# A change to a kernel

A Trainium2 kernel in raw Bass. Each change is traced through the code before it is run; then its result is given, and at the end why.

## The inputs

From the reference program:

~~~python
D_MODEL = 1024
BATCH = 1
SEQ = 512
DEPTH = 2
N_A_LAYERS = DEPTH // 2
N_B_LAYERS = DEPTH - N_A_LAYERS
HG_HEADS = 8
HG_DIM = D_MODEL // HG_HEADS
HG_CHUNK = 32
SW_Q_HEADS = 16
SW_KV_HEADS = 4
SW_HEAD_DIM = D_MODEL // SW_Q_HEADS
SW_GROUP = SW_Q_HEADS // SW_KV_HEADS
SW_WINDOW = 128
REL_BUCKETS = 32
REL_MAX_DIST = 128
FFN_DIM = 2816
CONV_WIDTH = 3
ALPHA = (2.0 * DEPTH) ** 0.25
BETA = (8.0 * DEPTH) ** -0.25
LN_EPS = 1e-5
RMS_EPS = 1e-6
DEPTH_2 = 1
HEAD_DIM = 64
MIX_WIDTH = D_MODEL
POOL_WIDTH = MIX_WIDTH // 4
POOL_GROUPS = 4
POOL_GROUP_DIM = POOL_WIDTH // POOL_GROUPS
POOL_WINDOWS = (2, 4, 8, 16)
FOX_WIDTH = MIX_WIDTH // 2
FOX_HEADS = FOX_WIDTH // HEAD_DIM
MEM_HEADS = 4
MEM_WIDTH = MEM_HEADS * HEAD_DIM
N_MEM = 256
Q_BLOCK = 128
EPS = 1e-6
SPLIT_SIZES = (POOL_WIDTH, POOL_WIDTH, FOX_WIDTH, FOX_WIDTH, FOX_WIDTH, FOX_HEADS, FOX_WIDTH, MEM_WIDTH, MEM_WIDTH)
IN_WIDTH = sum(SPLIT_SIZES)
_drawn_inputs = setup_inputs
def setup_inputs(seed=0):
    out = dict(first_inputs(seed))
    for name, value in second_inputs(seed + 1).items():
        if name != "x":
            out[name + "_2"] = value
    return out
def setup_inputs(seed=0):
    import zlib
    import numpy as np
    out = dict(_drawn_inputs(seed))
    spreads = {}
    factors = {'hgrn_lb_logits': 4.292,
     'hgrn_gnorm_w': 8.0,
     'swa_sinks': 8.0,
     'rel_bias': 4.137,
     'ffn_conv_b': 8.0,
     'norm_g_2': 6.59,
     'pool_scale_2': 8.0,
     'fox_q_g_2': 8.0,
     'fox_k_g_2': 8.0,
     'mem_norm_g_2': 8.0,
     'mem_q_g_2': 8.0,
     'mem_k_g_2': 8.0}
    for name, (base, spread) in spreads.items():
        noise = np.random.default_rng([zlib.crc32(name.encode()), seed]).standard_normal(out[name].shape)
        drawn = base * np.exp(spread * noise) if base else spread * noise
        out[name] = __import__('jax').numpy.asarray(drawn.astype(out[name].dtype))
    for name, factor in factors.items():
        out[name] = (out[name] * factor).astype(out[name].dtype)
    return out
~~~

## The kernel

This version passes the check below. Parts that the changes do not touch are left out, as marked.

~~~python
from contextlib import ExitStack
import numpy as np
import concourse.bass as bass
from concourse import mybir
F32 = mybir.dt.float32
F32R = mybir.dt.float32r
U32 = mybir.dt.uint32
ALU = mybir.AluOpType
ACT = mybir.ActivationFunctionType
AX_X = mybir.AxisListType.X
P = 128
D = 1024
KB = D // P
T = 512
TT = T // P
FFN = 2816
FB = FFN // P
# ... lines 18 to 30 left out
NUDGE = 48
# ... lines 32 to 61 left out
def build(nc, stream, x_t, mem_t, params, consts, masks, sinks, rel_in, w_pool, out):
# ... lines 63 to 67 left out
    with ExitStack() as ctx:
        def sb(name, shape, dt=F32, scope=ctx):
            return scope.enter_context(nc.sbuf_tensor(name, shape, dt))
        def sem(name):
            return ctx.enter_context(nc.semaphore(name))
# ... lines 73 to 76 left out
        with ExitStack() as s:
            KK1, BB1, QQ1 = (sb(n, [P, 2, T], F32, s) for n in ("KK1", "BB1", "QQ1"))
            VV1 = sb("VV1", [P, TT, 2 * P], F32, s)
# ... lines 80 to 119 left out
            sb("OH_TAIL", [P, 2 * T + P], F32, s)
            sb("OL_HEAD", [P, 4, T], F32, s)
            PS = sb("PS", [P, 2, T], F32, s)
        with ExitStack() as s:
            REL = sb("REL", [BUCKETS, SWH + 2 * P], F32, s)
            ROWS = sb("ROWS", [SWH, 2 * P], F32, s)
        with ExitStack() as s:
            OHX = sb("OH", [P, KB * T + NUDGE], F32R, s)
            sb("OH_GAP", [P, P - NUDGE], F32, s)
            OLX = sb("OL", [P, KB * T + NUDGE], F32R, s)
            sb("OL_GAP", [P, 32], F32, s)
            with ExitStack() as s1:
                E1, E2, KK0, BB0, EB, QQ0, QI, KD = (
                    sb(n, [P, 2, T], F32, s1) for n in ("E1", "E2", "KK0", "BB0", "EB", "QQ0", "QI", "KD"))
                DD = sb("DD", [P, 2, 2, T], F32, s1)
                QT = sb("QT", [P, 2, 2, T], F32, s1)
                KT_ = sb("KT_", [P, 2, 2, T], F32, s1)
                SS = sb("SS", [P, 2, TT, P], F32, s1)
                VV0 = sb("VV0", [P, TT, 2 * P], F32, s1)
                KK, BB, QQ, VV = (KK0, KK1), (BB0, BB1), (QQ0, QQ1), (VV0, VV1)
            with ExitStack() as s1:
                BIAS = sb("BIAS", [P, SWH, P], F32, s1)
                sb("BIAS_GAP", [P, SWH, P], F32, s1)
                KT = sb("KT", [P, 2, T], F32, s1)
                VT = sb("VT", [P, TT, 2 * P], F32, s1)
# ... lines 145 to 151 stand in the diff
                MS = sb("MS", [P, KB, MEM], F32, s1)
            with ExitStack() as s1:
                WH3 = sb("WH3", [P, 2048], F32R, s1)
                with ExitStack() as s2:
                    RAW3 = sb("RAW3", [P, 2048], F32, s2)
                WL3 = sb("WL3", [P, 2048], F32R, s1)
                sb("NEXT_GAP", [P, 24 * 256], F32, s1)
                WH2 = sb("WH2", [P, 2048], F32R, s1)
                with ExitStack() as s2:
                    RAW2 = sb("RAW2", [P, 2048], F32, s2)
                WL2 = sb("WL2", [P, 2048], F32R, s1)
            with ExitStack() as s1:
                FBC = sb("FBC", [P, 2, 2, T], F32, s1)
                QMN = sb("QMN", [P, 2, T], F32, s1)
                KM = sb("KM", [P, 2, MEM], F32, s1)
                VM = sb("VM", [P, 2, MEM], F32, s1)
                QKN = sb("QKN", [P, 2, 2, T], F32, s1)
                VF = sb("VF", [P, TT, T], F32, s1)
                SG = sb("SG", [P, 6, T], F32, s1)
                PL2 = sb("PL2", [P, 3, 2, T], F32, s1)
                PT2 = sb("PT2", [P, 2, 2, T], F32, s1)
                FG_ = SG[0:8, 2:6]
            with ExitStack() as s1:
                sb("FBC_GAP", [P, 2, 2, T], F32, s1)
                PD = sb("PD", [P, 2, T], F32, s1)
# ... lines 177 to 183 left out
        with ExitStack() as s:
            GHX = sb("GH", [P, FB * T + NUDGE], F32R, s)
            sb("GH_GAP", [P, P - NUDGE], F32, s)
            GLX = sb("GL", [P, FB * T + NUDGE + P], F32R, s)
# ... lines 188 to 205 left out
        OH, OL, GH, GL = plain_rows(OHX, KB), plain_rows(OLX, KB), plain_rows(GHX, FB), plain_rows(GLX, FB)
        OHN, OLN, GHN, GLN = nudged_rows(OHX, KB), nudged_rows(OLX, KB), nudged_rows(GHX, FB), nudged_rows(GLX, FB, NUDGE + P)
        bank = [ctx.enter_context(nc.psum_tensor(f"pair{i}", [P, 2, T], F32)) for i in range(4)]
        def bk(i):
            return bank[i // 2][:, i % 2]
        PIECES = ((0,), (1,), (2, 3), (4, 5), (6, 7))
        w_loaded = [sem("w_loaded0"), sem("w_loaded1")]
        e_loaded = [sem("e_loaded0"), sem("e_loaded1")]
        e_hi, e_lo = sem("e_hi"), sem("e_lo")
        w_hi, w_lo, hg_lo, w_used = sem("w_hi"), sem("w_lo"), sem("hg_lo"), sem("w_used")
        consts_in, rel_loaded, mem_loaded = sem("consts_in"), sem("rel_loaded"), sem("mem_loaded")
        x_loaded = [sem(f"x_loaded{q}") for q in range(len(PIECES))]
        first_loaded = [sem(f"first_loaded{q}") for q in range(len(PIECES) - 1)] + [w_loaded[0]]
        first_hi, first_lo, x_high, par_in = sem("first_hi"), sem("first_lo"), sem("x_high"), sem("par_in")
        x_back, inv_loaded = sem("x_back"), sem("inv_loaded")
        a_ready, ah_ready, o_ready, g_ready = sem("a_ready"), sem("ah_ready"), sem("o_ready"), sem("g_ready")
        m_ready, mh_ready = sem("m_ready"), sem("mh_ready")
        rel_mm, rows_made, rows_stored, bias_loaded = (sem(n) for n in ("rel_mm", "rows_made", "rows_stored", "bias_loaded"))
        lb_shifted, lb_exp = sem("lb_shifted"), sem("lb_exp")
        f_sig, fg_made, lf_made, b_made, q_made, gate_made = (
            sem(n) for n in ("f_sig", "fg_made", "lf_made", "b_made", "q_made", "gate_made"))
        eb_exp, kd_shifted, kd_exp, kd_made = (sem(n) for n in ("eb_exp", "kd_shifted", "kd_exp", "kd_made"))
        level_shifted, level_exp, level_made, level_mm, level_picked = (
            sem(n) for n in ("level_shifted", "level_exp", "level_made", "level_mm", "level_picked"))
        v_copied = sem("v_copied")
        kd_turned, kd_copied, kv_mm, state_made, o_mm, o_squared, o_summed, o_rstd, o_free = (
            sem(n) for n in ("kd_turned", "kd_copied", "kv_mm", "state_made", "o_mm", "o_squared", "o_summed", "o_rstd", "o_free"))
        r_done, y_ready, y_squared, y_summed, var_made, rstd_made, normed = (
            sem(n) for n in ("r_done", "y_ready", "y_squared", "y_summed", "var_made", "rstd_made", "normed"))
        y_added, y2_added = sem("y_added"), sem("y2_added")
        h_squared, h_summed, h_rstd, t_made = (sem(n) for n in ("h_squared", "h_summed", "h_rstd", "t_made"))
        m_squared, m_added, m_summed, m_rstd, tm_made = (sem(n) for n in ("m_squared", "m_added", "m_summed", "m_rstd", "tm_made"))
        u_read, a_silu = sem("u_read"), sem("a_silu")
# ... lines 239 to 245 stand in the diff
        z_taken, z_abs, z_exp, f_made, f_stored = (sem(n) for n in ("z_taken", "z_abs", "z_exp", "f_made", "f_stored"))
        f_bcast = [sem("f_bcast0"), sem("f_bcast1")]
        pooled, pool_mm = sem("pooled"), sem("pool_mm")
        out_ready, stored = sem("out_ready"), sem("stored")
        def wcols(slot):
            return (WH[slot][:, :].rearrange("p (k c) -> p k c", k=8), WL[slot][:, :].rearrange("p (k c) -> p k c", k=8))
        def wrows(slot):
            return (WH[slot][:, :].rearrange("p (k c) -> p k c", k=2), WL[slot][:, :].rearrange("p (k c) -> p k c", k=2))
        def halves(ap, m):
            return ap.rearrange("p h (n w m) -> p (h n) w m", w=2, m=m)
        SW_UNITS = [("sw", b, (2 * h, 2 * h + 1)) for b in range(8) for h in range(2)]
        SQ_CHUNK = (N_KV + 1, N_KV + 3, N_KV + 4, N_KV + 5)
        SV_CHUNK = N_KV + 2
        SO_BANK = (6, 7, 0, 1, 2, 3, 4, 5)
        LAST_UNITS = [("mem", b, (2 * h, 2 * h + 1)) for b in range(2) for h in range(2)] + \
                     [("fox", j, (n,)) for j in range(4) for n in range(TT)]
        V_BANK = (4, 5, 6, 7)
        QK_CHUNK = (N_QK0, N_GM + 1, N_GM + 3, N_GM + 5)
        E_CHUNK = (N_GM + 2, N_GM + 4, N_GM + 6, N_GM + 7)
        OUT_PAIR = (3, 1, 0, 2)
        OUT_BANK = (6, 7, 0, 1, 2, 3, 5, 4)
        DOWN_BANK = (4, 5, 6, 7, 0, 1, 2, 3)
        U_LAST = len(SW_UNITS)
        def keys_in(unit):
            return 2 * P if unit[0] == "mem" else (unit[2][0] + 1) * P
# ... lines 271 to 290 left out
        LN_LAST = (N_HO + 3, N_D0 + 10, N_SO + 3, N_D1 + 10)
# ... lines 292 to 306 left out
        def _(sp):
# ... lines 308 to 357 left out
            sp.wait_ge(pv_mm, 16)
# ... lines 359 to 375 left out
        def _(pool):
            def split_cols(n, raw, w, skip):
                pool.wait_ge(w_hi, hi_done(n, skip))
                for q in range(4):
                    part = slice(512 * q, 512 * q + 512)
                    pool.tensor_tensor(WL[w][:, part], RAW[raw][:, part], WH[w][:, part].bitcast(F32),
                                       ALU.subtract).then_inc(w_lo, 1)
            def split_rows(n, raw, w, skip):
# ... lines 384 to 386 left out
                for q in range(4):
                    part = slice(256 * q, 256 * q + 256)
                    pool.tensor_tensor(wl[:, :, part], raw[:, :, part], wh[:, :, part].bitcast(F32),
                                       ALU.subtract).then_inc(w_lo, 1)
# ... lines 391 to 407 left out
        def _(pe):
# ... lines 409 to 436 left out
            def tok_chunk(n, slot, outs, c0, c1, xh, xl, last=True, mid=None, ts=None):
                ts = ts or range(len(outs))
                wh, wl = wcols(slot)
                for t in ts:
                    if mid and t == 2:
                        mid()
                    for k in range(KB):
                        if t == 0 and k % 2 == 0:
                            lo_ready(n, k // 2)
                        mm = three(outs[t], xh[:, k, t * P:t * P + P], xl[:, k, t * P:t * P + P],
                                   wh[:, k, c0:c1], wl[:, k, c0:c1], k == 0, k == KB - 1)
# ... lines 448 to 519 left out
            def next_chunks(idx):
                c0 = LN_LAST[idx] + 1
                ks = [2 * p + c for p in LN_PAIRS[idx] for c in range(2)]
                banks = {c0 + c: tuple(bk(2 * pair + m) for m in range(2)) for c, pair in enumerate(LN_NEXT[idx])}
                def part(n, half, places):
                    wh, wl = wcols(slot(n))
                    ts = cols_of(half)
                    for i in places:
# ... lines 528 to 530 left out
                        if (half, i) == (0, 0):
                            pe.wait_ge(y_ready, 8 * idx + 6 + n - c0)
# ... lines 533 to 539 left out
                for places in ((0, 1), (2, 3)):
                    part(c0, 0, places)
                    part(c0 + 1, 0, places)
# ... lines 543 to 546 left out
                part(c0, 0, range(4, 8))
                part(c0 + 1, 0, range(4, 8))
                for places in ((0, 1), (2, 3), range(4, 8)):
                    part(c0, 1, places)
                    part(c0 + 1, 1, places)
            def hgrn(it, last):
                kk, bb, qq, vv = KK[it % 2], BB[it % 2], QQ[it % 2], VV[it % 2]
                pair_a, pair_b = bank[2], bank[3]
                def level(lv):
# ... lines 556 to 559 left out
                    for h in range(2):
                        for c in range(TT):
# ... lines 562 to 571 left out
                def turn_kd():
                    pe.wait_ge(kd_made, it + 1)
                    pe.wait_ge(level_picked, 8 * it + 1)
                    for h in range(2):
                        for c in range(TT - 1):
                            mm = pe.transpose(pair_b[:, h, c * P:c * P + P], KD[:, h, c * P:c * P + P], con["ident"])
                    mm.then_inc(kd_turned, 1)
                def chunk_states():
# ... lines 580 to 582 left out
                    for h in range(2):
                        for c in range(TT - 1):
# ... lines 585 to 587 left out
                def outputs():
                    pe.wait_ge(state_made, it + 1)
                    pe.wait_ge(level_picked, 8 * it + 8)
                    for h in range(2):
                        for c in range(TT):
# ... lines 593 to 620 left out
                def mixed(j, m):
# ... lines 622 to 626 left out
                    row_chunk(N_HO + j, (N_HO + j) % 2, j, OH, OL, j == 0, False, ms=(m,))
# ... lines 628 to 688 left out
            def values(it, ts):
                n = HG_V[it]
                outs = [bk(2 + i // 2)[:, 256 * (i % 2):256 * (i % 2) + 256] for i in range(TT)]
# ... lines 692 to 701 left out
            def mix_rest():
                pe.wait_ge(o_rstd, 4)
                pe.wait_ge(o_free, 4)
                for j in range(2):
                    pe.wait_ge(o_ready, 2 * j + 2)
                    row_chunk(N_HO + j, (N_HO + j) % 2, j, OH, OL, j == 0, False, ms=range(4, 8))
                last_rows(0, OHN, OLN)
# ... lines 709 to 748 left out
            def sw_piece(c, piece):
                if piece == 0 and c == 1:
                    pe.wait_ge(v_copied_sw, 1)
                n = SQ_CHUNK[c]
                col_chunk(n, slot(n), (bk(6), bk(7)), AH, AL, ks=(2 * piece, 2 * piece + 1))
            def sw_value(t):
                outs = [bk(6 + i // 2)[:, 256 * (i % 2):256 * (i % 2) + 256] for i in range(TT)]
                tok_chunk(SV_CHUNK, slot(SV_CHUNK), outs, 0, 256, AH, AL, ts=(t,))
            def sw_mixed(j, ms):
                row_chunk(N_SO + j, slot(N_SO + j), j, OH, OL, j == 0, False, ms=ms, at=SO_BANK)
            def sw_score(i):
                _, b, tiles = SW_UNITS[i]
                if i == 0:
                    pe.wait_ge(k_copied, 1)
                if i % 4 == 0:
                    pe.wait_ge(qb_copied, i // 4 + 1)
                if i:
                    pe.wait_ge(s_taken, i)
                for t, n in enumerate(tiles):
                    nk = min(n + 1, 2)
                    for x in range(2):
                        mm = pe.matmul(bk(x)[:, 256 * t + (2 - nk) * P:256 * t + 256],
                                       QB[64 * x:64 * x + 64, b, n * P:n * P + P],
                                       KT[64 * x:64 * x + 64, b // 4, (n + 1 - nk) * P:(n + 1) * P], start=True, stop=True)
                mm.then_inc(s_mm, 1)
            def sw_turn(i):
# ... lines 775 to 786 stand in the diff
                    nk = min(n + 1, 2)
                    for x in range(2):
# ... lines 789 to 795 stand in the diff
            sw_value(0)
            sw_score(0)
            sw_value(1)
            sw_value(2)
            sw_score(1)
            sw_value(3)
            sw_piece(1, 0)
            for u in range(16):
                if u + 2 < 16:
                    sw_score(u + 2)
                if u == 0:
                    pe.wait_ge(qb_copied, 1)
                if u == 1:
                    sw_piece(1, 3)
                if u in (3, 4, 5, 7, 8, 9):
                    sw_half(2 + u // 6, (u - 2) % 4, 0)
                    sw_half(2 + u // 6, (u - 2) % 4, 1)
                if u == 11:
                    sw_mixed(0, (0,))
                if u == 12:
                    sw_mixed(0, (1,))
                if u == 13:
                    pe.wait_ge(o_ready, 12)
                    sw_mixed(1, (0,))
                if u == 14:
                    sw_mixed(1, (1,))
                if u == 15:
                    pe.wait_ge(l_ready, 16)
                    sw_mixed(0, (2, 3))
                sw_turn(u)
                if u == 0:
                    sw_piece(1, 1)
                    sw_piece(1, 2)
                if u == 1:
                    pe.wait_ge(v_copied_sw, 1)
                if u:
                    sw_weigh(u - 1)
                if u in (2, 6):
                    sw_half(2 + u // 6, 0, 0)
                    sw_half(2 + u // 6, 0, 1)
                if u == 10:
# ... lines 837 to 842 stand in the diff
            sw_mixed(0, (6, 7))
            sw_mixed(1, (2, 3, 4, 5, 6, 7))
            last_rows(2, OHN, OLN)
            next_chunks(2)
            ffn(1, N_F1, N_D1)
            def rms_sums(half):
                ts = cols_of(half)
                for i, p in enumerate(LN_PAIRS[3]):
                    pe.wait_ge(h_squared, 4 * half + i + 1)
                    for c in range(2):
                        mm = pe.matmul(bk(6 + half)[:, ts], con["mean"], SQ2[:, half, i, c], start=i == 0 and c == 0, stop=i == 3 and c == 1)
                mm.then_inc(h_summed, 1)
            def head_sum(i):
                pe.wait_ge(n_squared, i + 1)
                pe.matmul(bk(5), con["mean64"], SQH[:, :], start=True, stop=True).then_inc(n_summed, 1)
            def half(n, m):
                wh, wl = wcols(slot(n))
                for k in range(KB):
                    if m == 0 and k % 2 == 0:
                        lo_ready(n, k // 2)
                    mm = three(bk(6 + m), wh[:, k, m * P:m * P + P], wl[:, k, m * P:m * P + P], AH[:, k], AL[:, k], k == 0, k == KB - 1)
                mm.then_inc(w_used if m else half_mm, 1)
            def query_key(j, m):
                if j == 0:
                    pe.wait_ge(fox_v, 2)
# ... lines 868 to 876 left out
            def value(part, t):
# ... lines 878 to 887 left out
                if t == TT - 1:
# ... lines 889 to 909 left out
            def turn(i):
                pe.wait_ge(p_ready, U_LAST + i + 1)
                pe.wait_ge(pt_ready, U_LAST + i)
# ... lines 913 to 916 left out
                mm.then_inc(p_turned, 1)
            def weigh(i):
                kind, b, tiles = LAST_UNITS[i]
                pe.wait_ge(pt_ready, U_LAST + i + 1)
                if ends_pair(i - 1):
                    pe.wait_ge(o_taken, i // 2 if kind == "mem" else 2 + b)
                for t, n in enumerate(tiles):
                    blocks = keys_in(LAST_UNITS[i]) // P
                    for x in range(2):
                        for kb in range(blocks):
                            c0 = b * P + 64 * x
                            mm = pe.matmul(bk(4)[64 * x:64 * x + 64, n * P:n * P + P], (VM if kind == "mem" else VF)[:, kb, c0:c0 + 64],
                                           PT2[:, i % 2, x, 256 * t + kb * P:256 * t + kb * P + P], start=kb == 0, stop=kb == blocks - 1)
                mm.then_inc(pv_mm, 1)
# ... lines 931 to 936 left out
            def mixed_out(j, ms):
                row_chunk(N_OUT + j, slot(N_OUT + j), OUT_PAIR[j], OH, OL, j == 0, j == 3, ms=ms, at=OUT_BANK)
# ... lines 939 to 1021 left out
        def _(act):
            def split_hi(n, raw, w, loads, used):
                if not (isinstance(n, int) and n >= N_ALL):
# ... lines 1025 to 1027 left out
                    act.activation(WH[w][:, :], RAW[raw][:, :], ACT.Copy).then_inc(w_hi, 1)
# ... lines 1029 to 1032 left out
            def split_extra(n):
                i, w = EXTRAS.index(n), slot(n)
                act.wait_ge(e_loaded[i % 2], 16 * (i // 2 + 1))
                act.activation(WH[w][:, :], RAW[w][:, :], ACT.Copy).then_inc(e_hi, 1)
# ... lines 1037 to 1041 left out
            for q, ks in enumerate(PIECES):
                part = slice(256 * ks[0], 256 * ks[-1] + 256)
                act.wait_ge(first_loaded[q], 16)
                act.activation(WH[0][:, part], RAW[0][:, part], ACT.Copy).then_inc(first_hi, 1)
                act.wait_ge(x_loaded[q], 16)
                for m in ks:
                    act.activation(AH[:, m], H[:, m], ACT.Copy).then_inc(x_high, 1)
# ... lines 1049 to 1086 left out
            def value(it):
# ... lines 1088 to 1090 left out
                act.activation(VV[it % 2][:, :, :].rearrange("p (a b) c -> p a (b c)", a=2), bank[1][:, :, :], ACT.Copy).then_inc(v_copied, 1)
# ... lines 1092 to 1103 left out
            def hgrn(it, last):
# ... lines 1105 to 1107 left out
                act.activation(KD[:, :, 0:3 * P], bank[3][:, :, 0:3 * P], ACT.Copy).then_inc(kd_copied, 1)
# ... lines 1109 to 1131 left out
            act.dma_start(bias_rows.rearrange("t h j -> h t j"),
                          ROWS[:, :].unsqueeze(1).broadcast_to([SWH, P, 2 * P])).then_inc(rows_stored, 16)
# ... lines 1134 to 1150 left out
            def layer_norm(idx, g, b, load=None):
                c0 = LN_LAST[idx] + 1
# ... lines 1153 to 1160 left out
                def gain(half, i):
                    p, ts = LN_PAIRS[idx][i], cols_of(half)
                    act.wait_ge(normed, 8 * idx + 4 * half + i + 1)
                    for m in (2 * p, 2 * p + 1):
                        act.activation(H[:, m, ts], H[:, m, ts], ACT.Identity, bias=b[:, m:m + 1], scale=g[:, m:m + 1])
                        if i == 0:
                            act.drain()
                            act.activation(AH[:, m, ts], H[:, m, ts], ACT.Copy).then_inc(ah_ready, 1)
                    if i:
                        act.drain()
                        act.activation(AH[:, 2 * p:2 * p + 2, ts], H[:, 2 * p:2 * p + 2, ts], ACT.Copy).then_inc(ah_ready, 1)
# ... lines 1172 to 1182 left out
                def high(half, p):
                    ts, ms = cols_of(half), slice(2 * p, 2 * p + 2)
                    act.wait_ge(t_made, 4 * half + p + 1)
                    act.activation(AH[:, ms, ts], TN[:, ms, ts], ACT.Copy).then_inc(ah_ready, 1)
                for i in range(4):
                    square(0, i)
                if idx == 3:
                    square(1, 0)
                    spread(0)
                    act.wait_ge(w_used, c0)
                    split_extra(c0 + 1)
# ... lines 1194 to 1200 left out
                    split_early(c0 + 2)
                    act.wait_ge(w_used, c0 + 1)
# ... lines 1203 to 1210 left out
                    split_next(c0 + 1)
# ... lines 1212 to 1214 left out
                    act.activation(VM[:, :, :], bk(2).rearrange("p (t c) -> p t c", t=2), ACT.Copy).then_inc(vm_copied, 1)
# ... lines 1216 to 1228 left out
                if load:
                    act.wait_ge(w_used, c0)
# ... lines 1231 to 1238 left out
                split_early(c0 + 2)
            def ffn(n_in, n_down, layer):
# ... lines 1241 to 1254 left out
                if layer == 1:
                    act.wait_ge(tm_made, KB)
                    for half in range(2):
                        act.activation(MH[:, 4 * half:4 * half + 4], MT[:, 4 * half:4 * half + 4], ACT.Copy).then_inc(mh_ready, 1)
# ... lines 1259 to 1270 left out
            act.wait_ge(o_ready, 8)
            split_extra(N_F0 + 1)
            split_next(N_HO)
            split_next(N_HO + 1)
            act.dma_start(MTA[:, :, :], mem_t[:, 0:4]).then_inc(mem_loaded, 16)
            act.dma_start(MTB[:, :, :], mem_t[:, 4:8]).then_inc(mem_loaded, 16)
            layer_norm(0, par["mix_g"][:, 0:8], par["mix_b"][:, 0:8])
            ffn(N_F0, N_D0, 0)
            act.preload_act_table_set("natural_log_exp_and_others")
            def load_bias():
                act.wait_ge(rows_stored, 16)
                act.dma_start(BIAS[:, :, :], bias_toeplitz).then_inc(bias_loaded, 16)
                act.dma_start(PM[:, :, :], consts[:, NCON + 2 * T:].rearrange("p (k t) -> p k t", k=2)).then_inc(bias_loaded, 16)
            layer_norm(1, par["ffn_g"][:, 0:8], par["ffn_b"][:, 0:8], load_bias)
            def sw_expo(i):
                s = i % 3
                act.drain()
                act.wait_ge(l_ready, i + 1)
                for r in range(4):
                    row = PL[:, s, r, 0:P + 1]
                    ins = act.activation(row, row, ACT.Exp, bias=NMAX[:, s, r:r + 1], accum_out=SUMS[:, s, r:r + 1])
                ins.then_inc(p_exp, 1)
            def sw_sink(i):
                _, b, _ = SW_UNITS[i]
                if i >= 3:
# ... lines 1296 to 1301 stand in the diff
                act.activation(QB[:, 2 * c:2 * c + 2], pair[:, :, :], ACT.Copy, scale=SCALE).then_inc(qb_copied, 1)
            act.wait_ge(w_used, N_KV + 1)
            act.activation(KT[:, :, :], bank[0][:, :, :], ACT.Copy).then_inc(k_copied, 1)
            sw_query(0)
            split_next(SQ_CHUNK[0])
            for i in range(3):
                sw_sink(i)
            sw_expo(0)
            act.wait_ge(w_used, SV_CHUNK + 1)
            act.activation(VT[:, :, :].rearrange("p (a b) c -> p a (b c)", a=2), bank[3][:, :, :], ACT.Copy).then_inc(v_copied_sw, 1)
            split_next(SV_CHUNK)
            for i in range(16):
                if i + 1 < 16:
                    sw_expo(i + 1)
                if 3 <= i + 2 < 16:
# ... lines 1317 to 1323 stand in the diff
            split_next(N_SO + 1)
            layer_norm(2, par["mix_g"][:, 8:16], par["mix_b"][:, 8:16])
            ffn(N_F1, N_D1, 1)
            act.preload_act_table_set("natural_log_exp_and_others")
            def expo(i):
                kind, _, tiles = LAST_UNITS[i]
                s = i % 3
                act.drain()
                act.wait_ge(l_ready, U_LAST + i + 1)
                for r in range(2 * len(tiles)):
                    row = PL2[:, s, r // 2, 256 * (r % 2):256 * (r % 2) + 256] if kind == "mem" else PL2[:, s, r, 0:keys_in(LAST_UNITS[i])]
                    ins = act.activation(row, row, ACT.Exp, bias=NMAX[:, s, r:r + 1], accum_out=SUMS[:, s, r:r + 1])
                ins.then_inc(p_exp, 1)
            def query_square(j):
                act.wait_ge(half_mm, 1 if j == 0 else 2 * j + 1)
                square_head(3 + 2 * j, bk(6))
            def key_square(j):
                act.wait_ge(w_used, QK_CHUNK[j] + 1)
                square_head(4 + 2 * j, bk(7))
                split_next(QK_CHUNK[j])
            def gate(j, second):
                act.preload_act_table_set("silu_and_others")
                act.wait_ge(w_used, E_CHUNK[j] + 1)
                if j == 2:
                    act.wait_ge(o_ready, 18)
                act.activation(SG[:, (2, 3, 0, 1)[j]], bk(6), ACT.Silu)
                act.activation(second, bk(7), ACT.Copy if j < 2 else ACT.Silu).then_inc(sg_made, 1)
# ... lines 1351 to 1355 left out
            act.activation(VF[:, 0:2], bank[2][:, :, :], ACT.Copy).then_inc(fox_v, 1)
            split_next(N_V)
            act.wait_ge(w_used, N_V + 2)
            act.activation(VF[:, 2:4], bank[3][:, :, :], ACT.Copy).then_inc(fox_v, 1)
# ... lines 1360 to 1380 left out
            for u in range(20):
# ... lines 1382 to 1387 left out
                act.wait_ge(p_turned, U_LAST + u + 1)
                if u >= 2:
                    act.wait_ge(pv_mm, U_LAST + u - 1)
                w = keys_in(LAST_UNITS[u]) * len(LAST_UNITS[u][2])
                act.activation(PT2[:, u % 2, :, 0:w], bank[1][:, :, 0:w], ACT.Copy).then_inc(pt_ready, 1)
# ... lines 1393 to 1426 left out
        def _(dve):
            for q, ks in enumerate(PIECES):
                part = slice(256 * ks[0], 256 * ks[-1] + 256)
                dve.wait_ge(first_hi, q + 1)
                dve.tensor_tensor(WL[0][:, part], RAW[0][:, part], WH[0][:, part].bitcast(F32), ALU.subtract).then_inc(first_lo, 1)
                for m in ks:
                    dve.wait_ge(x_high, m + 1)
                    dve.tensor_tensor(AL[:, m], H[:, m], AH[:, m].bitcast(F32), ALU.subtract).then_inc(a_ready, 1)
            def split_lo(n):
                if n in BY_DVE:
# ... lines 1437 to 1440 left out
                    for half in range(2):
                        part = (slice(None), slice(None), slice(512 * half, 512 * half + 512)) if n >= N_HO else (slice(None), slice(1024 * half, 1024 * half + 1024))
                        dve.tensor_tensor(wl[part], raw[part], wh[part].bitcast(F32), ALU.subtract).then_inc(hg_lo, 1)
# ... lines 1444 to 1447 left out
            for i in range(2):
                ins = dve.tensor_tensor(LB[:, 2 + i], lb[:, i], LB[:, 0], ALU.subtract)
# ... lines 1450 to 1460 left out
            dve.tensor_tensor(LB[:, 0], LB[:, 2], LB[:, 1], ALU.mult)
            dve.drain()
            dve.tensor_scalar(LB[:, 1], LB[:, 0], -1.0, 1.0, ALU.mult, ALU.add)
# ... lines 1464 to 1467 left out
            def forget(it):
                dve.wait_ge(f_sig, it + 1)
                for h in range(2):
                    col = slice(2 * it + h, 2 * it + h + 1)
                    dve.tensor_scalar(E1[:, h], E1[:, h], LB[:, 1, col], LB[:, 0, col], ALU.mult, ALU.add)
                dve.drain()
                dve.tensor_scalar(KK[it % 2][:, :, :], E1[:, :, :], -1.0, 1.0, ALU.mult, ALU.add)
                dve.drain()
                dve.tensor_scalar(E1[:, :, :], E1[:, :, :], TINY, None, ALU.max).then_inc(fg_made, 1)
            def scan(it):
                dve.wait_ge(lf_made, it + 1)
                for h in range(2):
                    ins = dve.tensor_tensor_scan(BB[it % 2][:, h], con["carry"], E1[:, h], 0.0, ALU.mult, ALU.add)
                ins.then_inc(b_made, 1)
                dve.drain()
            def shift(it, lv):
                m = 64 >> lv
                b4, d4 = halves(BB[it % 2][:, :, :], m), halves(DD[:, lv % 2], m)
                mid = b4[:, :, 0, m - 1:m].broadcast_to([P, 2 * T // (2 * m), m])
                dve.tensor_tensor(d4[:, :, 1], b4[:, :, 1], mid, ALU.subtract)
                dve.tensor_tensor(d4[:, :, 0], mid, b4[:, :, 0], ALU.subtract).then_inc(level_shifted, 1)
            def scale_qk(it, lv):
# ... lines 1490 to 1494 left out
                dve.tensor_tensor(halves(QT[:, s], m)[:, :, 1], halves(QQ[it % 2][:, :, :], m)[:, :, 1], d4[:, :, 1], ALU.mult)
                dve.tensor_tensor(halves(KT_[:, s], m)[:, :, 0], halves(KK[it % 2][:, :, :], m)[:, :, 0], d4[:, :, 0],
                                  ALU.mult).then_inc(level_made, 1)
                dve.drain()
            def pick(it, lv):
# ... lines 1500 to 1504 left out
                if lv < 2:
                    late = "p h (c b d m) -> p (h c) b d m"
                    sums = bank[b][:, :, :].rearrange(late, c=TT, d=2, m=m)[:, :, :, 1]
# ... lines 1508 to 1511 left out
                else:
                    mask = MASK[:, lv - 2].bitcast(U32).unsqueeze(1).broadcast_to([P, 2, P])
# ... lines 1514 to 1517 left out
                if lv == LEVELS:
                    dve.drain()
                    for x in range(0, P, BLK):
                        ins = dve.tensor_copy(SS[x:x + BLK, :, :, x:x + BLK], SB[x:x + BLK].rearrange("p h (c t) -> p h c t", c=TT))
                ins.then_inc(level_picked, 1)
            def key_shift(it):
                b4 = BB[it % 2][:, :, :].rearrange("p h (c t) -> p (h c) t", t=P)
                dve.tensor_tensor(KD[:, :, :].rearrange("p h (c t) -> p (h c) t", t=P),
                                  b4[:, :, P - 1:P].broadcast_to([P, 8, P]), b4, ALU.subtract).then_inc(kd_shifted, 1)
            def states(it):
                dve.wait_ge(kv_mm, it + 1)
                dve.tensor_copy(ST[:, :, 0:P], bank[2][:, :, 0:P])
                for c in range(1, TT - 1):
                    dve.drain()
                    for h in range(2):
                        ins = dve.scalar_tensor_tensor(ST[:, h, c * P:c * P + P], ST[:, h, (c - 1) * P:c * P],
                                                       EB[:, h, c * P + P - 1:c * P + P], bank[2][:, h, c * P:c * P + P],
                                                       ALU.mult, ALU.add)
                ins.then_inc(state_made, 1)
            def normalise(it):
                dve.wait_ge(o_rstd, it + 1)
                dve.tensor_tensor(E1[:, :, :], bank[2][:, :, :], E1[:, :, :], ALU.mult).then_inc(o_free, 1)
                dve.drain()
                dve.wait_ge(gate_made, it + 1)
                dve.scalar_tensor_tensor(E1[:, :, :], E1[:, :, :], par["gnorm"], E2[:, :, :], ALU.mult, ALU.mult)
                dve.drain()
                oh, ol = (OH, OL) if it < 2 else (OHN, OLN)
                r = 2 * (it % 2)
                dve.tensor_copy(oh[:, r:r + 2], E1[:, :, :])
                dve.drain()
                for h in range(2):
                    dve.tensor_tensor(ol[:, r + h], E1[:, h], oh[:, r + h].bitcast(F32), ALU.subtract).then_inc(o_ready, 1)
            def query_decay(it):
# ... lines 1551 to 1553 left out
                dve.tensor_tensor(QI[:, :, :], QQ[it % 2][:, :, :], EB[:, :, :], ALU.mult)
            def key_decay(it):
                dve.wait_ge(kd_exp, it + 1)
                dve.tensor_tensor(KD[:, :, :], KD[:, :, :], KK[it % 2][:, :, :], ALU.mult).then_inc(kd_made, 1)
# ... lines 1558 to 1615 left out
            def extra_low(n):
                i, w = EXTRAS.index(n), slot(n)
                dve.wait_ge(e_hi, i + 1)
                for half in range(2):
                    part = slice(1024 * half, 1024 * half + 1024)
                    dve.tensor_tensor(WL[w][:, part], RAW[w][:, part], WH[w][:, part].bitcast(F32),
                                      ALU.subtract).then_inc(e_lo, 1)
            def layer_norm(idx):
# ... lines 1624 to 1627 left out
                def both(ap):
                    return ap.unsqueeze(1).broadcast_to([P, 2, T // 2])
                def add(half, i):
# ... lines 1631 to 1637 left out
                    dve.scalar_tensor_tensor(y, y, ALPHA, bank[at[2 * pairs[i]] // 2][:, :, cols_of(half)],
                                             ALU.mult, ALU.add).then_inc(y_ready, 1)
# ... lines 1640 to 1653 left out
                def variance(half):
# ... lines 1655 to 1659 left out
                    dve.tensor_tensor(VAR[:, ts], MEAN[:, ts], MEAN[:, ts], ALU.mult)
                    dve.drain()
                    dve.wait_ge(y_summed, 4 * idx + 2 * half + 2)
                    dve.tensor_tensor(VAR[:, ts], second, VAR[:, ts], ALU.subtract)
                    dve.drain()
                    dve.tensor_scalar(VAR[:, ts], VAR[:, ts], 0.0, None, ALU.max).then_inc(var_made, 1)
                def centre(half, i):
                    y = block_of(i, half)
                    dve.tensor_tensor(y, y, both(MEAN[:, cols_of(half)]), ALU.subtract)
                    dve.drain()
                def scale(half, i):
# ... lines 1671 to 1673 left out
                    dve.tensor_tensor(y, y, both(VAR[:, cols_of(half)]), ALU.mult).then_inc(normed, 1)
                def low(half, i):
                    p, ts = pairs[i], cols_of(half)
                    for c in ((0, 1), (1, 2)) if i == 0 else ((0, 2),):
                        dve.wait_ge(ah_ready, 10 * idx + 5 * half + (c[1] if i == 0 else i + 2))
                        ms = slice(2 * p + c[0], 2 * p + c[1])
                        dve.tensor_tensor(AL[:, ms, ts], H[:, ms, ts], AH[:, ms, ts].bitcast(F32), ALU.subtract).then_inc(a_ready, 1)
                def gained(half, p):
# ... lines 1682 to 1684 left out
                    for m in (2 * p, 2 * p + 1):
                        ins = dve.scalar_tensor_tensor(TN[:, m, ts], H[:, m, ts], par["norm_g"][:, m:m + 1], VAR[:, ts], ALU.mult, ALU.mult)
                    ins.then_inc(t_made, 1)
                def last_low(half, p):
                    ts, ms = cols_of(half), slice(2 * p, 2 * p + 2)
                    dve.wait_ge(ah_ready, 30 + 4 * half + p + 1)
                    dve.tensor_tensor(AL[:, ms, ts], TN[:, ms, ts], AH[:, ms, ts].bitcast(F32), ALU.subtract).then_inc(a_ready, 1)
# ... lines 1692 to 1772 left out
            def ffn(layer, n_in, first):
                def conv(out_, src, ab, j):
                    for c in range(2):
                        blk = bass.ds(2 * j + c, 1)
                        tap = [CONVW[:, layer, t, ab, blk] for t in range(3)]
                        dve.tensor_scalar(out_[:, c], src[:, c], tap[2], CONVB[:, layer, ab, blk], ALU.mult, ALU.add)
                    for d in (1, 2):
                        dve.drain()
                        for c in range(2):
                            blk = bass.ds(2 * j + c, 1)
                            ins = dve.scalar_tensor_tensor(out_[:, c, d:T], src[:, c, 0:T - d], CONVW[:, layer, 2 - d, ab, blk],
                                                           out_[:, c, d:T], ALU.mult, ALU.add)
                    return ins
                def unit(j, pair_a, pair_b, gh=GH, gl=GL, row=0):
# ... lines 1787 to 1794 left out
                    dve.tensor_tensor(CA[:, :, :], CA[:, :, :], CB[:, :, :], ALU.mult)
# ... lines 1796 to 1799 left out
                    dve.tensor_tensor(gl[:, pair], CA[:, :, :], gh[:, pair].bitcast(F32), ALU.subtract).then_inc(g_ready, 1)
# ... lines 1801 to 1820 left out
            def sw_logits(i):
                _, b, tiles = SW_UNITS[i]
                both = PL[:, i % 3, :, 0:P].rearrange("p (x t) s -> p x t s", t=2)
                scores = bank[0][:, :, :].rearrange("p x (t k s) -> p (x t) k s", t=2, k=2)
                before, own = scores[:, :, 0], scores[:, :, 1]
                bias = BIAS5[:, b // 4, :, b % 4].unsqueeze(2).broadcast_to([P, 2, 2, P])
                dve.drain()
                dve.wait_ge(s_mm, i + 1)
                if tiles[0] == 0:
                    pair = LATER.unsqueeze(1).broadcast_to([P, 2, P])
                    dve.copy_predicated(own[:, 0::2], pair, con["causal"].unsqueeze(1).broadcast_to([P, 2, P]))
                    dve.copy_predicated(own[:, 1::2], pair, before[:, 1::2])
                else:
                    dve.copy_predicated(own, LATER.unsqueeze(1).broadcast_to([P, 4, P]), before)
                dve.drain()
                if i >= 3:
                    dve.wait_ge(p_turned, i - 2)
                dve.tensor_tensor(both, own.rearrange("p (x t) s -> p x t s", t=2), bias, ALU.add).then_inc(s_taken, 1)
                dve.drain()
                dve.wait_ge(sink_put, i + 1)
                dve.tensor_reduce(NMAX[:, i % 3], PL[:, i % 3, :, 0:P + 1], AX_X, ALU.max, negate=True).then_inc(l_ready, 1)
            def sw_weights(i):
                s = i % 3
                dve.wait_ge(p_exp, i + 1)
                dve.reciprocal(RDEN[:, s], SUMS[:, s])
                dve.drain()
                dve.tensor_tensor(PL[:, s, :, 0:P], PL[:, s, :, 0:P], RDEN[:, s].unsqueeze(2).broadcast_to([P, 4, P]),
                                  ALU.mult).then_inc(p_ready, 1)
            def sw_part(i):
# ... lines 1850 to 1865 stand in the diff
            for i in range(16):
                if i + 1 < 16:
                    sw_logits(i + 1)
                if i:
                    sw_part(i - 1)
# ... lines 1871 to 1876 stand in the diff
            extra_low(N_F1)
            layer_norm(2)
            ffn(1, N_F1, LN_NEXT[2])
            dve.wait_ge(w_used, N_D1 + 6)
            dve.wait_ge(m_rstd, 1)
            for m in range(KB):
                dve.scalar_tensor_tensor(MT[:, m], (MTA if m < 4 else MTB)[:, m % 4], par["mem_g"][:, m:m + 1], MR[:, :],
                                         ALU.mult, ALU.mult).then_inc(tm_made, 1)
            for half in range(2):
                ms = slice(4 * half, 4 * half + 4)
                dve.wait_ge(mh_ready, half + 1)
                dve.tensor_tensor(ML[:, ms], MT[:, ms], MH[:, ms].bitcast(F32), ALU.subtract).then_inc(m_ready, 1)
            extra_low(N_MEM)
            layer_norm(3)
            dve.wait_ge(n_rstd, 1)
            for x in range(2):
                ins = dve.scalar_tensor_tensor(KM[:, x], bank[0][:, x, 0:MEM], par["mem_kg"], RH[:, x * MEM:x * MEM + MEM], ALU.mult, ALU.mult)
            ins.then_inc(n_made, 1)
            def head_norm(i, b, gain, out_):
                dve.wait_ge(n_rstd, i + 1)
                dve.scalar_tensor_tensor(out_, bk(b), gain, RH[:, :], ALU.mult, ALU.mult).then_inc(n_made, 1)
            head_norm(1, 2, par["mem_qg"], QMN[:, 0])
            dve.wait_ge(w_used, N_FG + 1)
            dve.tensor_scalar(FG_[:, 0], bk(1)[0:8], par["forget_b"][0:8], None, ALU.add).then_inc(z_taken, 1)
            dve.drain()
            dve.scalar_tensor_tensor(FG_[:, 1], FG_[:, 0], -1.0, FG_[:, 0], ALU.mult, ALU.max).then_inc(z_abs, 1)
# ... lines 1903 to 1906 left out
            dve.tensor_tensor(FG_[:, 2], FG_[:, 2], FG_[:, 1], ALU.subtract)
            dve.drain()
            dve.tensor_tensor_scan(FG_[:, 3], con["one"][0:8].broadcast_to([8, T]), FG_[:, 2], 0.0, ALU.mult, ALU.add).then_inc(f_made, 1)
# ... lines 1910 to 1912 left out
            def pool_sums(part):
# ... lines 1914 to 1925 left out
                if part == 2:
# ... lines 1927 to 1930 left out
                    dve.tensor_tensor(PD[:, :, :], PD[:, :, :], INV[:, :, :], ALU.mult)
                    dve.drain()
                    dve.tensor_tensor(PD[:, :, :], PD[:, :, :], PU[:, :, :], ALU.subtract).then_inc(pooled, 1)
            def pool_out(b):
                dve.wait_ge(pool_mm, b + 1)
                dve.wait_ge(sg_made, 4 + b)
                dve.scalar_tensor_tensor(TP[:, :], bk(5), par["pool_scale"][:, b:b + 1], SG[:, 4 + b], ALU.mult, ALU.mult)
                dve.drain()
                dve.tensor_copy(OH[:, b], TP[:, :])
                dve.drain()
                dve.tensor_tensor(OL[:, b], TP[:, :], OH[:, b].bitcast(F32), ALU.subtract).then_inc(o_ready, 1)
                dve.drain()
            def logits(i):
# ... lines 1944 to 1949 left out
                if i >= 3:
                    dve.wait_ge(p_turned, U_LAST + i - 2)
                if kind == "mem":
                    dve.tensor_scalar(rows, bank[0][:, :, :], SCALE, None, ALU.mult)
# ... lines 1954 to 1956 left out
                else:
                    if tiles[0] == 0:
                        dve.wait_ge(f_bcast[b % 2], 16 * (b // 2 + 1))
                    dve.scalar_tensor_tensor(rows, bank[0][:, :, 0:w], SCALE, FBC[:, b % 2, :, 0:w], ALU.mult, ALU.subtract)
                    dve.drain()
                    diag = rows[:, :, w - P:w]
                    dve.tensor_tensor(diag, diag, con["causal"].unsqueeze(1).broadcast_to([P, 2, P]), ALU.add)
                    dve.drain()
                    dve.tensor_reduce(nmax, rows, AX_X, ALU.max, negate=True).then_inc(l_ready, 1)
            def weights(i):
# ... lines 1967 to 1971 left out
                for r in range(n_rows):
                    row = PL2[:, s, r // 2, w * (r % 2):w * (r % 2) + w] if kind == "mem" else PL2[:, s, r, 0:w]
                    ins = dve.tensor_scalar(row, row, RDEN[:, s, r:r + 1], None, ALU.mult)
                ins.then_inc(p_ready, 1)
            def take(i):
                dve.drain()
                dve.wait_ge(pv_mm, U_LAST + i + 1)
                dve.wait_ge(sg_made, (1, 1, 2, 3, 4, 5)[i // 2 if i < 4 else 1 + i // 4])
                dve.tensor_tensor(TO, bk(4), SG[:, gate_of(LAST_UNITS[i])], ALU.mult).then_inc(o_taken, 1)
            def mix(i):
                row = mixed_row(LAST_UNITS[i])
                dve.drain()
                dve.tensor_copy(OH[:, row], TO)
                dve.drain()
                dve.tensor_tensor(OL[:, row], TO, OH[:, row].bitcast(F32), ALU.subtract).then_inc(o_ready, 1)
# ... lines 1987 to 2063 left out
def kernel(**inputs):
# ... lines 2065 to 2091 left out
    ua, ga, qb, kb, vb, fb, gb, qm, gm = np.cumsum([0, 256, 256, 512, 512, 512, 8, 512, 256])
# ... lines 2093 to 2095 left out
    qk = [col_chunks(w, [[(qb + P * j, qb + P * j + P), (kb + P * j, kb + P * j + P)]])[0] for j in range(4)]
# ... lines 2097 to 2137 left out
~~~

## The check

Each version is built for the chip and then run in the instruction-level simulator with its race detector on. The run must end, and the outputs must be finite and agree with the reference within bounds. A version can fail by a data race, a semaphore race, a deadlock, NaN or inf, wrong values, a read of memory that it has not written, or a refusal by the build. The simulator fills memory that was never written with NaN and refuses most reads of bytes that still belong to an earlier tile.

## Change 1, to the kernel above

~~~diff
--- before.py
+++ after.py
@@ -145,7 +145,8 @@
                 QB = sb("QB", [P, 8, T], F32, s1)
                 PL = sb("PL", [P, 3, 4, P + 8], F32, s1)
                 PM = sb("PM", [P, 2, P], F32, s1)
-                sb("PM_GAP", [P, 10 * P], F32, s1)
+                VD = sb("VD", [P, TT - 1, 2 * P], F32, s1)
+                sb("PM_GAP", [P, 4 * P], F32, s1)
                 PT = sb("PT", [P, 2, 2, 4, P], F32, s1)
             with ExitStack() as s1:
                 sb("MS_GAP", [P, 40 * 256], F32, s1)
@@ -239,7 +240,7 @@
         k_copied, v_copied_sw, qb_copied = sem("k_copied"), sem("v_copied_sw"), sem("qb_copied")
         s_mm, l_ready, p_exp, p_ready, p_turned, pt_ready, pv_mm = (
             sem(n) for n in ("s_mm", "l_ready", "p_exp", "p_ready", "p_turned", "pt_ready", "pv_mm"))
-        s_taken = sem("s_taken")
+        s_taken, pt_full, oh_put, vd_made = sem("s_taken"), sem("pt_full"), sem("oh_put"), sem("vd_made")
         n_squared, n_summed, n_rstd, n_made = (sem(n) for n in ("n_squared", "n_summed", "n_rstd", "n_made"))
         fox_v_mm, fox_v, vm_copied, half_mm, o_taken = (sem(n) for n in ("fox_v_mm", "fox_v", "vm_copied", "half_mm", "o_taken"))
         sg_made, pool_w_loaded, sink_put = sem("sg_made"), sem("pool_w_loaded"), sem("sink_put")
@@ -775,12 +776,16 @@
                 pe.wait_ge(p_ready, i + 1)
                 if i >= 2:
                     pe.wait_ge(pt_ready, i - 1)
+                    pe.wait_ge(pt_full, i - 1)
                 for r in range(4):
                     mm = pe.transpose(bk(2 + i % 2)[:, r * P:r * P + P], PL[:, i % 3, r, 0:P], con["ident"])
                 mm.then_inc(p_turned, 1)
             def sw_weigh(i):
                 _, b, tiles = SW_UNITS[i]
                 pe.wait_ge(pt_ready, i + 1)
+                pe.wait_ge(pt_full, i + 1)
+                if i == 0:
+                    pe.wait_ge(vd_made, 1)
                 if i % 2 == 0 and b >= 2:
                     pe.wait_ge(o_ready, 8 + b - 1)
                 for t, n in enumerate(tiles):
@@ -789,7 +794,7 @@
                         for kb in range(nk):
                             c0 = (b // 4) * P + 64 * x
                             mm = pe.matmul(bk(4 + b % 2)[64 * x:64 * x + 64, n * P:n * P + P],
-                                           VT[:, n + 1 - nk + kb, c0:c0 + 64],
+                                           (VT[:, n] if kb == nk - 1 else VD[:, n - 1])[:, c0:c0 + 64],
                                            PT[:, i % 2, kb + 2 - nk, 2 * x + t], start=kb == 0, stop=kb == nk - 1)
                 mm.then_inc(pv_mm, 1)
             pe.wait_ge(m_rstd, 1)
@@ -837,6 +842,7 @@
                     pe.wait_ge(qb_copied, 4)
                     pe.wait_ge(o_ready, 10)
             pe.wait_ge(pt_ready, 16)
+            pe.wait_ge(pt_full, 16)
             sw_weigh(15)
             sw_mixed(0, (4, 5))
             pe.wait_ge(o_ready, 16)
@@ -1296,6 +1302,14 @@
                     act.wait_ge(p_turned, i - 2)
                 act.activation(PL[:, i % 3, :, P].rearrange("p (x t) -> p x t", t=2),
                                SINK3[:, b // 4, :, b % 4].unsqueeze(2).broadcast_to([P, 2, 2]), ACT.Copy).then_inc(sink_put, 1)
+            def sw_full(i):
+                act.wait_ge(p_turned, i + 1)
+                if i >= 2:
+                    act.wait_ge(pv_mm, i - 1)
+                act.activation(PT[:, i % 2, 1].rearrange("p r t -> p (r t)"), bk(2 + i % 2), ACT.Copy).then_inc(pt_full, 1)
+            def sw_high(b):
+                act.wait_ge(pv_mm, 2 * b + 2)
+                act.activation(OH[:, b] if b < 4 else OHN[:, b - 4], bk(4 + b % 2), ACT.Copy).then_inc(oh_put, 1)
             def sw_query(c):
                 pair = bank[1] if c == 0 else bank[3]
                 act.wait_ge(w_used, SQ_CHUNK[c] + 1)
@@ -1317,7 +1331,12 @@
                     sw_sink(i + 2)
                 if i in (1, 5, 9):
                     sw_query((i + 3) // 4)
+                sw_full(i)
+                if i >= 2 and i % 2 == 0:
+                    sw_high((i - 2) // 2)
+                if i in (1, 5, 9):
                     split_next(SQ_CHUNK[(i + 3) // 4])
+            sw_high(7)
             split_extra(N_F1 + 1)
             split_next(N_SO)
             split_extra(N_F1)
@@ -1850,16 +1869,13 @@
                 dve.wait_ge(p_turned, i + 1)
                 if i >= 2:
                     dve.wait_ge(pv_mm, i - 1)
-                turned = bk(2 + i % 2).rearrange("p (r t) -> p r t", r=4).unsqueeze(1).broadcast_to([P, 2, 4, P])
-                dve.tensor_tensor(PT[:, i % 2], turned, PM[:, :, :].unsqueeze(2).broadcast_to([P, 2, 4, P]),
-                                  ALU.mult).then_inc(pt_ready, 1)
+                turned = bk(2 + i % 2).rearrange("p (r t) -> p r t", r=4)
+                dve.tensor_tensor(PT[:, i % 2, 0], turned, PM[:, 0].unsqueeze(1).broadcast_to([P, 4, P]), ALU.mult).then_inc(pt_ready, 1)
             def sw_finish(b):
                 o = bk(4 + b % 2)
                 oh, ol = (OH[:, b], OL[:, b]) if b < 4 else (OHN[:, b - 4], OLN[:, b - 4])
                 dve.drain()
-                dve.wait_ge(pv_mm, 2 * b + 2)
-                dve.tensor_copy(oh, o)
-                dve.drain()
+                dve.wait_ge(oh_put, b + 1)
                 dve.tensor_tensor(ol, o, oh.bitcast(F32), ALU.subtract).then_inc(o_ready, 1)
             dve.wait_ge(bias_loaded, 32)
             sw_logits(0)
@@ -1871,6 +1887,9 @@
                 if i >= 3 and i % 2:
                     sw_finish((i - 3) // 2)
                 sw_weights(i)
+                if i == 0:
+                    dve.wait_ge(v_copied_sw, 1)
+                    dve.tensor_tensor(VD[:, :, :], VT[:, 0:TT - 1], VT[:, 1:TT], ALU.subtract).then_inc(vd_made, 1)
             sw_part(15)
             sw_finish(7)
             extra_low(N_F1 + 1)
~~~

### Trace

1. The hunks in order.
 - Scope hunk: adds `VD` [P, 3, 256] F32 and cuts `PM_GAP` from 10P to 4P.
 - Semaphores: adds `pt_full`, `oh_put`, `vd_made`.
 - `sw_turn`: adds a `pt_full` wait on i-1 before it writes bank 2+i%2.
 - `sw_weigh`: adds waits on `pt_full` i+1 and once on `vd_made`. The stationary operand becomes `VT[:, n]` or `VD[:, n-1]`.
 - PE tail: adds a wait for `pt_full` 16.
 - ACT: adds `sw_full` (bank 2+i%2 to `PT[:, i%2, 1]`) and `sw_high` (bank 4+b%2 to `OH`/`OHN`). `split_next` moves behind them.
 - DVE: `sw_part` writes only `PT[:, i%2, 0]`. `sw_finish` waits for `oh_put` instead of `pv_mm`, and its `tensor_copy` and one drain go. `VD` is built at i == 0.

2. Space. `VD` takes 3·256·4 = 3072 B. The gap falls by 6·128·4 = 3072 B, so `PT` keeps its address and the total is unchanged.

3. Who else owns `VD`'s bytes? Taking SWH = 16 (`SW_Q_HEADS`), within the scope: BIAS 0–8192, gap to 16384, KT to 20480, VT to 24576, QB to 40960, PL to 47488, PM to 48512, VD to 51584, gap to 53632, PT to 61824.
 - `MS` lies at 40960–49152 and `WH2` at 40960–49152.
 - `RAW2`/`WL2` lie at 49152–57344 and `KT_` at 49152–57344.
 - `GL` covers the range too.

4. Is an old user still live at the `VD` write? PE runs `pe.wait_ge(m_rstd, 1)` before `sw_value(0)`, which follows the sums over `MS`. The hgrn and ffn(0) matmuls are earlier on PE, and the Trainium skill's TensorE page says matmuls start and complete in program order. DVE reaches the `VD` write after `sw_weights(0)`, hence after p_exp 1, l_ready 1 and s_mm 1. Those users are behind it.

5. Is a later user too early? The printed `sp.wait_ge(pv_mm, 16)` fits a load into this area. `RAW2` already overlaps `PT` (53632–57344), whose last reader is `sw_weigh(15)`, and that is also `VD`'s last reader. The load lines themselves are left out. ffn(1) writes `GL` on DVE after `sw_finish(7)`, which follows oh_put 8 and so pv_mm 16.

6. Is the algebra the same? Before: V[n-1]·(turned·PM0) + V[n]·(turned·PM1). Now: (V[n-1]−V[n])·(turned·PM0) + V[n]·turned. These agree if the masks are complementary, which the select in `sw_logits` implies (`LATER` positions take `before`, the others `own`).
 - `VT[:, 0:TT - 1]` minus `VT[:, 1:TT]` gives VD[j] = VT[j]−VT[j+1], so VD[n-1] is the needed difference.
 - n = 2: nk = 2; kb = 0 picks PT index 0 with VD[1], kb = 1 picks index 1 with VT[2].
 - n = 0: nk = 1; kb = 0 picks index 1 with VT[0].

7. Tile 0 now takes unmasked weights: does anything leak? For `tiles[0] == 0` the later positions of tile 0 receive `con["causal"]`, and the row sum from `accum_out` runs over those columns too. The old normalisation was already right only if their exponentials vanish. No leak.

8. Operand shapes. `sw_part`: [P,4,128] from one PSUM input times `PM[:, 0]` broadcast to [P,4,128]. `sw_full`: 512 to 512, F32 into SBUF. `VD`: two SBUF inputs, both from partition 0. `sw_high` writes F32R from PSUM as an ACT Copy, the same form as `WH`. All are legal.

9. Are the new buffers written before they are read? `vd_made` is waited on before `sw_weigh(0)`. DVE waits for `v_copied_sw` 1 before it reads `VT`. Each PT half has its own semaphore, and `sw_weigh(i)` waits for both at i+1.

10. First trips, for deadlock. ACT: expo(0), VT copy, then i = 0: expo(1), full(0) waits p_turned 1. PE reaches turn(0) after p_ready 1, which needs p_exp 1. DVE's `v_copied_sw` wait needs `sw_value(3)`, which stands behind only s_taken 1. DVE has already given s_taken 1 and 2.
 - i = 1: expo(2), sink(3), query(1) after `sw_piece(1, 3)` at u = 1, full(1) after turn(1). PE then needs pt_ready 1 (DVE part(0) at i = 1), pt_full 1 and vd_made 1 for weigh(0).
 - i = 2: full(2) needs p_turned 3 and pv_mm 1. high(0) needs pv_mm 2 from weigh(1) at u = 2, fed by pt_full 2 and by part(1) at DVE i = 2. No cycle.

11. Middle trip. At i = 5 ACT does expo(6), sink(7), query(2), full(5), then the split. query(2) needs the chunk finished by `sw_half` at u = 5, before turn(5). score(8) at u = 6 needs qb_copied 3, which comes before full(5). The delayed split is first needed by `sw_half(3, 0, ...)` after turn(6), and turn(6) needs p_exp 7, already given. It proceeds.

12. `sw_finish` lost its `pv_mm` wait and its drain. DVE i = 3: finish(0) waits oh_put 1 from ACT i = 2, and ACT's copy waited pv_mm 2, so bank 4 is complete transitively. The drain ordered the DVE copy before the subtract; that copy is now on ACT and `oh_put` increments on completion. weigh(4) waits o_ready 9, so PE does not rewrite bank 4 under either reader.

13. Last trips. ACT i = 14: expo(15), full(14), high(6) with pv_mm 14 from weigh(13) at u = 14. i = 15: full(15) with p_turned 16. PE waits pt_ready 16 and pt_full 16, runs weigh(15), and high(7) gets pv_mm 16. DVE finish(7) gets oh_put 8 and o_ready reaches 16. `sw_mixed(0, (4, 5))` writes banks 2 and 3 after both readers are done.

14. WAR on PT and banks. full(i) waits pv_mm i-1, so weigh(i-2) has left `PT[:, i%2, 1]`. turn(i) waits pt_ready and pt_full at i-1, so both readers of unit i-2 have left the bank. Each new semaphore has a single incrementing engine.

15. Can `sw_part(i)` on DVE and `sw_full(i)` on ACT read bank 2+i%2 together? Both start from `p_turned` i+1 and no line orders them. The Trainium skill's PSUM page counts ScalarE-read with VectorE-read in one bank and quadrant as a collision on hardware. In the check, neither access changes a byte, and every write to the bank is ordered against both reads. The printed lines do not show whether the detector counts read against read, so this stays open as the main risk.

16. Weighing: values, waits, space and lifetimes all close. The riskiest new access is the paired read of banks 2 and 3. Against PE's writes it is closed by `pe.wait_ge(pt_full, i - 1)` beside the `pt_ready` wait; between the two readers it has no order. Two reads leave no result dependent on order, so a pass is the likelier forecast, with a bank conflict report as the alternative.

Verdict before the run: it passes the check (chance of passing: 66 in 100).

### Result

The version failed with a data race.

~~~text
PsumBankConflict: PSUM bank conflict (core 0): DVE READ(pair1) and the earlier Activation READ(pair1) both use PSUM bank 2, partitions 0-31, and nothing orders them: the earlier instruction is Activation instruction #260 and engine DVE is only synchronized with Activation instructions through #254.
Prior Instruction I-7876 : ACT Activation wait:S[p_turned]>=1 out=[dt.float32@PT_set+512:[[2048, 128], [1, 512]]] in=[dt.float32@pair1_set:[[1024, 128], [1, 512]], 0, 1, 0] func=ActivationFunctionType.Copy  update:S[pt_full]++1
Current Instruction I-9714 : DVE TensorTensor wait:S[p_turned]>=1 out=[dt.float32@PT_set:[[2048, 128], [1, 512]]] in=[dt.float32@pair1_set:[[1024, 128], [1, 512]], dt.float32@PM_set:[[256, 128], [0, 4], [1, 128]]] op=AluOpType.mult  update:S[pt_ready]++1
~~~

## Trying a fix

Step 15 found it: the unordered bank-2 reads of pair1 are `sw_full(0)` on Activation (#260) and `sw_part(0)` on DVE, which knows Activation only through #254. A wait on `pt_full` in `sw_part` orders every unit, and `sw_full` already precedes it in loop order.

~~~diff
--- before.py
+++ after.py
@@ -1870,4 +1870,5 @@
                 if i >= 2:
                     dve.wait_ge(pv_mm, i - 1)
+                dve.wait_ge(pt_full, i + 1)
                 turned = bk(2 + i % 2).rearrange("p (r t) -> p r t", r=4)
                 dve.tensor_tensor(PT[:, i % 2, 0], turned, PM[:, 0].unsqueeze(1).broadcast_to([P, 4, P]), ALU.mult).then_inc(pt_ready, 1)
~~~

DVE now reads bank 2+i%2 only after `pt_full` reaches i+1. No cycle appears: `sw_part(i)` runs in DVE trip i+1, while `sw_full(i)` needs only turn(i), weigh(i-2) and ACT work fed by earlier DVE steps. `sw_high` and `sw_finish` are already ordered by `oh_put`. The remaining risk is a fault hidden behind this one, in `VD`'s bytes or the `OH` writes, where some neighbouring lines are left out. A pass is clearly likelier. Chance of passing: 87 in 100.

The patched version passed the check.

The pass confirms the added order on the chip's build and in the simulator; the patched version was not run on a chip. It cures the fault and gives up the overlap of the two reads. The kept `p_turned` wait is redundant, since `sw_full` waits for it. "needs only" is false: `sw_query` waits `act.wait_ge(w_used, SQ_CHUNK[c] + 1)`, fed by PE, and `sw_part(15)` runs after the loop. That no cycle arises rests also on lines that are left out, those of `sw_half` and of `split_next`; the pass shows that the run ends.

## Why change 1 failed

The Trainium skill's PSUM page gives the rule: two engines that use one bank and quadrant at the same time conflict even when both read. It reports error 1004 and mostly wrong data for overlapping ScalarE and VectorE reads, so a run on a chip would go wrong whenever these overlap. Not run on a chip. Before the change, DVE alone read these transposes, in one `tensor_tensor`.

The trace in hindsight. Step 15 found the pair, cited the page on read against read and kept it open as the main risk. It then weighed it by "In the check, neither access changes a byte", which is true but does not bear on a bank conflict. Step 16 went on to "Two reads leave no result dependent on order", which contradicts the same page. Step 16 applied the ordinary rule for memory, under which two reads never race, to PSUM banks, and forecast a pass from it.

The printed code was enough. The contrast was also there: for bank 4+b%2, `sw_finish` waits for `oh_put`, so its DVE read follows ACT's read, as step 12 noted.

The addresses of step 3 and the printed waits of steps 10 to 14 hold on recount. The list of step 3 is incomplete: `QT` (40960–49152) and `PL2` (45056–57344) overlap `VD` too, though neither caused the failure. In step 10, "behind only s_taken 1" is false: `sw_score(0)`, which also stands before `sw_value(3)`, waits for `k_copied` and `qb_copied`. What `split_next` splits is not printed, so step 11's first user of the delayed split has no support in the printed code.

To carry over. When a change splits the evacuation of a PSUM bank between ScalarE and VectorE, check that semaphores order the two readers, directly or through another engine. A shared wait on the producer does not order them, and two unordered reads in one bank and quadrant are a conflict.
